# A change to a kernel

A Trainium2 kernel in raw Bass. Each change is traced through the code before it is run; then its result is given, and at the end why.

## The inputs

From the reference program:

~~~python
D_MODEL = 1024
BATCH = 1
SEQ = 256
DEPTH = 2
CTX_LEN = 256
GRID_W = 64
GLA_HEADS = 4
GLA_KEY = D_MODEL // 2
GLA_VAL = D_MODEL
GLA_DK = GLA_KEY // GLA_HEADS
GLA_DV = GLA_VAL // GLA_HEADS
GLA_GATE_RANK = 16
GLA_TAU = 16.0
GLA_CHUNK = 64
MLA_HEADS = D_MODEL // 128
MLA_Q_RANK = 3 * D_MODEL // 8
MLA_KV_RANK = D_MODEL // 4
MLA_NOPE = 128
MLA_ROPE = 64
MLA_V = 128
MLA_SCALE = (MLA_NOPE + MLA_ROPE) ** -0.5
ROPE_F = MLA_ROPE // 4
ROPE_BASE = 10000.0
Q_BLOCK = 128
CONV_CH = D_MODEL
CONV_WIDTH = 31
D_FF = 128 * ((8 * D_MODEL // 3 + 127) // 128)
FFN_CONV_WIDTH = 3
DN_ALPHA = (2.0 * DEPTH) ** 0.25
DN_BETA = (8.0 * DEPTH) ** -0.25
NORM_EPS = 1e-6
IN_SPLITS = (GLA_KEY, GLA_KEY, GLA_VAL, GLA_VAL, GLA_GATE_RANK, GLA_GATE_RANK,
             MLA_Q_RANK, MLA_KV_RANK, MLA_ROPE, 2 * CONV_CH, 3 * D_MODEL)
N_IN = sum(IN_SPLITS)
N_MIXERS = 4
HEAD_DIM = 64
N_HEADS = D_MODEL // HEAD_DIM
ROT_DIM = HEAD_DIM // 4
ROPE_THETA = 500000.0
N_HEADS_DIL = 8
def setup_inputs(seed=0):
    out = dict(first_inputs(seed))
    for name, value in second_inputs(seed + 1).items():
        if name != "x":
            out[name + "_2"] = value
    return out
def setup_inputs(seed=0):
    import zlib
    import numpy as np
    out = dict(_drawn_inputs(seed))
    spreads = {}
    factors = {'ctx': 7.696,
     'c_ctx': 4.781,
     'b_ada': 5.178,
     'b_in': 8.0,
     'gla_wa_f': 8.0,
     'gla_ba_f': 8.0,
     'gla_wa_b': 8.0,
     'gla_ba_b': 8.0,
     'gla_norm_g': 8.0,
     'mla_q_norm': 8.0,
     'mla_kv_norm': 8.0,
     'mla_wuq': 8.0,
     'mla_wukv': 3.214,
     'mla_wo': 2.933,
     'conv_db': 8.0,
     'conv_ln_g': 8.0,
     'conv_ln_b': 8.0,
     'ffn_db': 8.0,
     'g_ple_2': 7.563}
    for name, (base, spread) in spreads.items():
        noise = np.random.default_rng([zlib.crc32(name.encode()), seed]).standard_normal(out[name].shape)
        drawn = base * np.exp(spread * noise) if base else spread * noise
        out[name] = __import__('jax').numpy.asarray(drawn.astype(out[name].dtype))
    for name, factor in factors.items():
        out[name] = (out[name] * factor).astype(out[name].dtype)
    return out
~~~

## The kernel

This version passes the check below. Parts that the changes do not touch are left out, as marked.

~~~python
import math
from contextlib import ExitStack
import numpy as np
import concourse.bass as bass
from concourse import mybir
F32 = mybir.dt.float32
F32R = mybir.dt.float32r
U8 = mybir.dt.uint8
I32 = mybir.dt.int32
ALU = mybir.AluOpType
ACT = mybir.ActivationFunctionType
AX = mybir.AxisListType.X
P = 128
D = 1024
KD = D // P
SEQ = 256
# ... lines 17 to 107 left out
class Plan:
# ... lines 109 to 112 left out
        self.strand, self.pool, self.turn = "gemm", None, {}
        self.on("gemm", *range(BANKS))
        self.first, self.count, self.chunk0 = {}, {}, {}
        self.units, self.unit_at, self.split_after = [], {}, {}
        self.narrow, self.narrow_done, self.narrow_first, self.narrow_after = [], [], {}, {}
# ... lines 118 to 121 left out
        self.first[name], self.count[name] = len(self.tile_at), n
# ... lines 123 to 130 left out
    def tiles(self, name, n):
        self.reserve(name, n)
        for j in range(n):
            self.place(self.first[name] + j)
# ... lines 135 to 158 left out
        self.narrow_first[name] = len(self.narrow)
# ... lines 160 to 180 left out
    def last(self, name):
        return self.first[name] + self.count[name] - 1
def build(nc, a, consts, late_consts, masks, const_at, out):
# ... lines 184 to 206 left out
    X, AH, AL, WH, WL, b_at = area(
# ... lines 208 to 223 left out
    XT, _ = area(g_at, ("token_rows", [P, 4, D]))
# ... lines 225 to 268 left out
    QK, V2, C2, PTK, P2, CS, SN, _ = area(
# ... lines 270 to 273 left out
    PW, _ = area(b_at + KD * 1024, ("ple_add", [P, KD, SEQ]))
# ... lines 275 to 284 left out
    RS, RSP, EPSC = GR[:, 0:SEQ], GR[:, SEQ:512], RSC[:, 2:3]
# ... lines 286 to 289 left out
    def unit_slot(u):
        first, branch, mix_out, up, late = (pl.unit_at[pl.first[name]] for name in ("co0.0", "co0.1", "wout0", "up0", "co1.0"))
# ... lines 292 to 342 left out
    pl = Plan()
# ... lines 344 to 353 left out
        pl.gemm(name, [(cols_chunk(w, c0), ends) for c0 in c0s], lambda i: split)
# ... lines 355 to 411 left out
    def window_tiles(l):
        win = W["w_in"][l].rearrange("(t p) n -> p t n", p=P)
        for items in window[l]:
            for what, *of in items:
# ... lines 416 to 418 left out
                elif what == "a":
                    m = of[0]
# ... lines 421 to 493 left out
    for l in range(2):
# ... lines 495 to 519 left out
        else:
            wd = W["w_in_dil_2"][0]
            pl.on("gemm", 0, 1, 2, 3)
            pl.narrow_gemm("dqk", [(cols_chunk(wd, g * 1536 + c), (1, 1)) for g in range(3)
# ... lines 524 to 544 left out
        pl.tiles(f"mpost{l}", 1)
        pl.tiles(f"fpre{l}", 1)
        wo = W["w_ff_out_2"][l].rearrange("(t p) n -> p t n", p=P)
        for h in range(2):
            pl.on("gemm", 0, 1, 2, 3)
# ... lines 550 to 562 stand in the diff
    pl.tiles("xout", 4)
    pe_done = {"gemm": nc.alloc_semaphore("pe_done"), "side": nc.alloc_semaphore("side_done")}
    bank_free = [nc.alloc_semaphore(f"bank_free{b}") for b in range(BANKS)]
    ring_in = [nc.alloc_semaphore(f"ring_in{s}") for s in range(RING)]
    events = {}
    def ev(name):
        if name not in events:
            events[name] = nc.alloc_semaphore(name)
        return events[name]
    def done(t):
        strand, count = pl.tile_at[t]
        return pe_done[strand], count
    def made(t):
        return pe_done[pl.tile_at[t][0]], 1
    def freed(t):
        return bank_free[pl.tile_bank[t]], pl.tile_use[t]
    def free(t):
        return bank_free[pl.tile_bank[t]], 1
    def bank(t, n0=0, n1=512):
        return PS[:, pl.tile_bank[t], n0:n1]
# ... lines 583 to 609 left out
    F, N = pl.first, pl.count
# ... lines 611 to 623 left out
        tiles = [("co", q) for q in range(2, 16)] + [("mo", m) for m in range(KD)]
# ... lines 625 to 632 left out
    core = ExitStack()
    block = core.enter_context(nc.Block())
    @block.sync
    def _(sp):
        for i, c in enumerate((a["c"][0], a["c_ctx"])):
            sp.dma_start(CT[:, i, :], c.rearrange("(t p) -> p t", p=P), allow_slow_non_contiguous=True).then_inc(ev("c_in"), 16)
        def small_loads(n):
            if n == 0:
                sp.dma_start(CN[:, :], consts).then_inc(ev("consts_in"), 16)
                for t in range(2):
                    sp.dma_start(XT[:, t, :], a["x"][0, t * P:(t + 1) * P, :]).then_inc(ev("tokens_in"), 16)
                    sp.dma_start(XT[:, 2 + t, :], a["ctx"][0, t * P:(t + 1) * P, :]).then_inc(ev("tokens_in"), 16)
            if n == pl.chunk0["gr0"] + 1:
                sp.dma_start(TD.rearrange("p a n -> p (a n)")[:, 0:masks.shape[1]], masks).then_inc(ev("masks_in"), 16)
            for l in range(2):
                if n == pl.chunk0[f"gr{l}"]:
                    if l:
                        sp.wait_ge(*done(pl.last("down0")))
                    sp.dma_start(BV[:, :], a["b_in"][l, C_V:C_V + D].partition_broadcast(P))\
                        .then_inc(ev("v_bias_in"), 16)
            if n == pl.chunk0["sqk"] + RING:
                sp.wait_ge(*done(pl.last("ln2_1")))
                sp.dma_start(C2[:, :], late_consts).then_inc(ev("late_in"), 16)
                sp.dma_start(CS[:, :].bitcast(I32), a["positions_2"][0].partition_broadcast(P))\
                    .then_inc(ev("late_in"), 16)
            for l in range(2):
                if n == (pl.chunk0["sqk"] + RING if l == 0 else pl.chunk0["ffin1.0"]):
                    if l:
                        sp.wait_ge(*done(F["pt0"]))
                    for t in range(2):
                        sp.dma_start(P2[:, t, :], a["p_2"][l, 0, t * P:(t + 1) * P, :]).then_inc(ev("ple_in"), 16)
        for n, loads in enumerate(pl.loads):
            small_loads(n)
            if n >= RING:
                if n - RING in pl.split_after:
                    sp.wait_ge(ev("w_lo"), pl.split_after[n - RING])
                elif n - RING in pl.narrow_after:
                    for v in range(pl.narrow_after[n - RING] - 2, pl.narrow_after[n - RING]):
                        sp.wait_ge(*low_made(v))
                else:
# ... lines 673 to 683 stand in the diff
        w = part(c, (0, kt, n))
        if kt == KD:
            return c, w[:, :, j * P:(j + 1) * P], KD
        half = (kt + 1) // 2
# ... lines 688 to 697 left out
    def _(pool):
# ... lines 699 to 715 left out
        pool.dma_start(XD, X[:, :, :].rearrange("p k n -> p (k n)")).then_inc(ev("x_saved"), 16)
        pool.wait_ge(ev("x_saved"), 16)
        pool.wait_ge(*done(pl.last("mo0.6")))
        pool.dma_start(X[:, :, :].rearrange("p k n -> p (k n)"), XD).then_inc(ev("x_back"), 16)
        pool.wait_ge(*done(pl.last("down0")))
# ... lines 721 to 723 left out
    def _(pe):
# ... lines 725 to 729 left out
        def parts(t, n, ready, tokens=None):
# ... lines 731 to 734 left out
            for tok in range(tokens or 1):
                for k in range(KD):
                    if ready:
                        ready(k)
                    for w, x in ((wh, AH), (wh, AL), (wl, AH)):
                        first, last = k == 0 and w is wh and x is AH, k == KD - 1 and w is wl
                        if tokens:
                            mm = pe.matmul(bank(t, tok * P, tok * P + P), x[:, k, tok * P:(tok + 1) * P], w[:, k, :],
                                           start=first, stop=last)
                        else:
                            mm = pe.matmul(bank(t, 0, n), w[:, k, :], x[:, k, 0:n], start=first, stop=last)
# ... lines 746 to 760 left out
        def value_rows(l):
            for c in range(4):
# ... lines 763 to 766 left out
                for half in range(2):
                    start_tile(t + half)
                    for j in range(2):
                        tok = slice((2 * half + j) * P, (2 * half + j + 1) * P)
# ... lines 771 to 829 left out
        def cols(name, kt, opnd, n, ready=None, after=lambda i: None, skip=0):
            c, t, seen = pl.chunk0[name] + skip // 2, F[name] + skip, 0
            while t <= pl.last(name):
# ... lines 833 to 872 left out
        def squares(t):
            ready = counter("squares", KD)
            def add(m):
                if m < 0:
                    return
                if m == 0:
                    start_tile(t)
                ready(m)
                mm = pe.matmul(bank(t, 0, SEQ), cn("ones"), SQ2[:, m, :], start=m == 0, stop=m == KD - 1)
                if m == KD - 1:
                    mm.then_inc(*made(t))
            return add
# ... lines 885 to 933 left out
        def narrow_down(l, ready):
            for m in range(KD):
# ... lines 936 to 938 left out
                for j in range(4):
                    v = pl.narrow_first[f"down{l}"] + 4 * m + j
                    pe.wait_ge(*low_made(v))
                    for i in range(narrow_weights(v)[2]):
                        if m == 0:
                            ready(k)
                        first, last = k == 0, k == FT1 - 1
# ... lines 946 to 954 left out
        def narrow_deep(name, half, ready, add=None):
            for m in range(KD):
                t = F[f"{name}.{half}"] + m
                start_tile(t)
                out = bank(t, 0, SEQ)
                for j in range(2):
                    v = pl.narrow_first[f"{name}.{half}"] + 2 * m + j
                    pe.wait_ge(*low_made(v))
                    for k in range(KD):
                        if m == 0:
                            ready(KD * j + k)
                        mm = thrice(out, v, k, HN[:, KD * j + k, :], j + k == 0, j == 1 and k == KD - 1)
                    mm.then_inc(*made(t))
                if add:
                    add(m - 1)
            if add:
                add(KD - 1)
# ... lines 972 to 1011 left out
        def turn(t, pairs):
            start_tile(t)
            for i, src in enumerate(pairs):
                mm = pe.transpose(bank(t, i * P, i * P + P), src, cn("ident"))
            mm.then_inc(*made(t))
# ... lines 1017 to 1025 left out
        def counter(name, n):
            n0 = counters.get(name, 0)
            counters[name] = n0 + n
            return lambda k: pe.wait_ge(ev(name), n0 + k + 1)
# ... lines 1030 to 1168 left out
        for l in range(2):
# ... lines 1170 to 1314 left out
            narrow_down(l, counter("ffn_h", FT1))
            last_added(F[f"ln2_{l}"], n, SQG if l else SQA)
        for l in range(2):
            if l == 0:
                run(narrow_cols("sqk", a_ready(), squares(F["mpre0"]), 3))
# ... lines 1320 to 1325 left out
                def logits(p):
# ... lines 1327 to 1329 left out
                    for j in range(2):
                        r = slice(64 * j, 64 * j + 64)
# ... lines 1332 to 1336 left out
                for p in range(9):
                    if p < 8:
                        t = F[f"sc{p}"]
                        start_tile(t)
                        counter("failures", 1)(0)
# ... lines 1342 to 1349 left out
                    if p:
                        t = F[f"so{p - 1}"]
                        start_tile(t)
                        counter("stick_exp", 1)(0)
# ... lines 1354 to 1364 left out
                add = squares(F["mpost0"])
                cols("b2out0", KD, B2, SEQ, lambda k: pe.wait_ge(*freed(F[f"so{k}"])), lambda i: add(i - 1))
            else:
                def rotated(i):
                    t = F["drot"] + i
                    start_tile(t)
                    pe.wait_ge(*freed(F["dqk"] + i))
                    pe.matmul(bank(t, 0, SEQ), cn("rot_partial"), QK[:, i, :], start=True, stop=True).then_inc(*made(t))
                for i, _ in enumerate(narrow_cols("dqk", a_ready(), squares(F["mpre1"]), 4)):
# ... lines 1374 to 1382 left out
                def dscores(u):
                    h, qt = u // 2, u % 2
                    r = slice(64 * (h % 2), 64 * (h % 2) + 64)
# ... lines 1386 to 1407 left out
                for u in range(17):
                    if u < 16:
                        counter("probs", 1)(0)
                        for jt in range(u % 2 + 1):
                            turn(F[f"d.t{u}"] + jt,
# ... lines 1413 to 1418 left out
                    pe.wait_ge(*freed(F[f"d.v{u}"]))
                add = squares(F["mpost1"])
                cols("b2out1", 4, B2, SEQ, None, lambda i: add(i - 1))
            add(KD - 1)
# ... lines 1423 to 1431 stand in the diff
            w = part(c, (0, 2, D))
            for m in range(KD):
                start_tile(t)
                for k in range(2):
                    mm = pe.matmul(bank(t, 0, SEQ), w[:, k, m * P:(m + 1) * P], PTK[:, k, :], start=k == 0, stop=k == 1)
# ... lines 1437 to 1446 stand in the diff
    def gla_parts(c, s, c0):
        return c[:, :, c0:c0 + SEQ].rearrange("p h (n w) -> p h n w", w=2 * s)
    def e_parts(n, s):
        return level_e(n).rearrange("p h (n w) -> p h n w", w=2 * s)
    def halves(d, s):
        return (slice(s, 2 * s), slice(0, s)) if d == 0 else (slice(0, s), slice(s, 2 * s))
    a_stages = ["m0", "f0", "m1", "f1", "s0", "t0", "u0", "s1", "t1", "u1"]
    a_before = [None, "mo0.6", "up0", "mo1.6", "up1", "sv", "ffin0.1", "pg0", "dv", "ffin1.1"]
    @block.scalar
    def _(act):
        def op(dst, src, f, inc, **kw):
            act.activation(dst, src, f, **kw).then_inc(*inc)
# ... lines 1459 to 1473 left out
        def split(u):
# ... lines 1475 to 1480 left out
            op(unit_parts(u)[0], w, ACT.Copy, (ev("w_hi"), 1))
# ... lines 1482 to 1488 left out
        def narrow(u, more=3):
            while n_narrow[0] <= u + more and narrow_near(n_narrow[0], u):
                v = n_narrow[0]
                n_narrow[0] += 1
                c, w, kn = narrow_weights(v)
                act.wait_ge(ring_in[c % RING], ring_count[c])
                if v >= 4:
                    act.wait_ge(pe_done["gemm"], pl.narrow_done[v - 4])
                op(NH[:, v % 4, 0:kn, :], w, ACT.Copy, (ev("narrow_hi"), 1))
        def square(m):
            op(SQ2[:, m, :], X[:, m, 0:SEQ], ACT.Square, (ev("squares"), 1))
        def high(g, m):
            op(AN[:, m, 0:SEQ], X[:, m, 0:SEQ], ACT.Copy, (ev("n_hi"), 1), scale=vec(g, m))
        def operand2(k, g, t, x_made, first):
            act.wait_ge(*done(pl.last(a_before[k])))
            for m in range(KD):
# ... lines 1505 to 1510 stand in the diff
            act.wait_ge(*done(t))
            own(x, bank(t, 0, SEQ), ACT.Ln, scale=1.0 / D, bias=EPSC)
            op(x, x, ACT.Exp, free(t), scale=-0.5)
        def ahead(t):
# ... lines 1515 to 1517 left out
        def modulated(dst, m, n_segs):
            for s in range(n_segs):
                i = slice(s * SEQ, (s + 1) * SEQ)
                ins = act.activation(dst[:, i], X[:, m, i], ACT.Identity, scale=GS[:, m, s:s + 1],
                                     bias=BS[:, m, s:s + 1])
            return ins
        def operand(k, l, what, n_segs):
            def one(m):
                if m == 0:
                    act.wait_ge(*done(pl.last(a_before[k])))
                modulated(AF[:, m, :], m, n_segs).then_inc(ev("operand_a"), 1)
            return one
        def operand_split(l):
            hi = AN[:, :, 0:SEQ] if l else AH
            def one(m):
                if m == 0:
                    act.wait_ge(*done(pl.last(a_before[2 * l + 1])))
# ... lines 1535 to 1538 left out
                op(hi[:, m, :], TD[:, m % 2, 0:toks(l)], ACT.Copy, (ev("a_hi"), 1))
# ... lines 1540 to 1548 left out
        def residual(name, l, what, n, sq, old, meanwhile={}):
            def square(m):
                act.wait_ge(ev("resid_sum"), x_sum[0] + m + 1)
                if m == 0 and old is not None:
                    act.wait_ge(*done(old))
                op(sq[:, m, 0:n], X[:, m, 0:n], ACT.Square, (ev("resid_sq"), 1))
            for m in range(KD):
# ... lines 1556 to 1561 left out
                for s in segs(l):
                    i = slice(s * SEQ, (s + 1) * SEQ)
                    ins = act.activation(TA[:, m % 2, i], bank(t, s * SEQ, (s + 1) * SEQ), ACT.Copy,
                                         scale=mod(l, what, m, s))
                ins.then_inc(*free(t))
                if m:
                    square(m - 1)
            square(KD - 1)
# ... lines 1570 to 1579 left out
        def rescale(l, g, b, m, n):
            op(X[:, m, 0:n], X[:, m, 0:n], ACT.Identity, (ev("x_ready"), 1), scale=vec(f"{g}{l}", m),
               bias=vec(f"{b}{l}", m))
        def scaled(l, g, b, n, then):
            root(TD[:, 3, 0:n])
            for m in range(KD):
                act.wait_ge(ev("normed"), normed[0] + 1)
                op(X[:, m, 0:n], X[:, m, 0:n], ACT.Identity, (ev("x_ready"), 1), scale=vec(f"{g}{l}", m),
# ... lines 1588 to 1602 left out
        def ada_rows(l, b):
# ... lines 1604 to 1609 left out
            for j in range(4):
                r = slice(32 * j, 32 * j + 2)
                ins = act.activation(AR[r, b % 4, :], bank(t, 0, P)[r, :], ACT.Copy)
# ... lines 1613 to 1630 left out
        def gla_item(l, what, of):
            if what == "ada":
                ada_slot()
            elif what == "g":
                m, t = of[0], F[f"conv{l}.{of[0]}"] + 1
# ... lines 1636 to 1643 left out
        def gla(l):
            n_steps = 16 * len(sets[l])
            def rectangles(l, c0, i):
                s, d = STEPS[i]
                for b in range(2):
# ... lines 1649 to 1653 left out
                    for g in range(0, P, 2 * s):
                        queries, keys = (slice(g + h.start, g + h.stop) for h in halves(d, s))
                        ins = act.activation(AT[keys, b, :, b * P + queries.start:b * P + queries.stop],
                                             src[keys, :, queries], ACT.Copy)
# ... lines 1658 to 1665 left out
            for n_step in range(n_steps):
# ... lines 1667 to 1684 left out
                if i == 15 and c0 == 0:
                    for d, cum in enumerate((CF, CB)):
                        act.wait_ge(*done(pl.last(f"ga{l}.{c0}.{12 + d}")))
# ... lines 1688 to 1704 left out
        for l in range(2):
            n = toks(l)
            if l == 0:
                act.wait_ge(*done(pl.last("vec")))
            else:
                act.wait_ge(*done(pl.last("down0")))
            act.wait_ge(ev("gate_w_in"), 96 * (l + 1))
            if l:
                act.wait_ge(*done(pl.last("ln2_0")))
            else:
                act.wait_ge(*done(pl.last("xin")))
# ... lines 1716 to 1753 left out
            act.wait_ge(*freed(pl.last(f"v{l}")))
# ... lines 1755 to 1786 left out
            def latent(m):
# ... lines 1788 to 1791 left out
                if m == 0:
                    act.wait_ge(*done(pl.last(f"gs{l}.0")))
# ... lines 1794 to 1853 left out
            def filler(name, q):
                if name == "mo":
                    if q == 0:
                        act.wait_ge(*done(pl.last(f"co{l}.7")))
# ... lines 1858 to 1863 left out
            def mla_high(h):
                for v in (u for u in range(n_units) if mla_unit(u)[0] == h):
                    act.wait_ge(*freed(F[f"m{l}.v{v}"]))
                op(mla_halves(l, h)[0], (B if l else QN)[:, h, 0:n], ACT.Copy, (ev("mla_hi"), 1))
            exps(0)
            exps(1)
            for u in range(0, n_units, 2):
                nk = 512 - sets[l][u // 16]
                for j in range(2):
# ... lines 1873 to 1876 left out
                    op(PT[:, j, 0:nk], bank(t, 0, nk), ACT.Copy, free(t))
# ... lines 1878 to 1889 left out
            for m in range(KD):
# ... lines 1891 to 1894 left out
                op(out_halves(l, m)[0], G[:, m, 0:n], ACT.Copy, (ev("out_hi"), 1))
            assert l or ada_seen[0] == 3 * len(ada_late)
            up, up1 = pl.unit_at.get(F[f"up{l}"]), pl.narrow_first["up1"]
# ... lines 1898 to 1902 left out
            residual(f"wout{l}", l, 2, n, SQB, pl.last(f"mo{l}.7"),
# ... lines 1904 to 1923 left out
            def hidden_high(m):
                act.wait_ge(ev("ffn_full"), FT1 * l + m + 1)
                op(H2N[:, m, 0:n], TD[:, 2 * (m % 2) + 1, 0:n], ACT.Copy, (ev("ffn_hi"), 1))
            for i in range(2 * FT1):
# ... lines 1928 to 1937 left out
                op(UP[:, 2 * half + m % 2, 0:len(segs(l)), 1:1 + SEQ],
                   bank(t, 0, n).rearrange("p (s n) -> p s n", n=SEQ), ACT.Copy, free(t))
# ... lines 1940 to 1954 left out
            if l == 0:
                down = pl.narrow_first["down0"]
# ... lines 1957 to 1963 left out
                residual(f"down{l}", l, 5, n, SQA, pl.last("up0"), {m: (lambda m=m: wide_weights(m)) for m in range(KD)})
# ... lines 1965 to 1968 left out
        resid2 = [0]
        act.wait_ge(ev("eps_set"), 1)
        def rows_scaled(name):
            for i in range(N[name]):
                t = F[name] + i
                narrow(pl.narrow_first[name] + 2 * i + 1, 2)
                act.wait_ge(*done(t))
                for k in range(2):
                    ins = act.activation(V2[:, k, i * 256:(i + 1) * 256], bank(t, k * 256, k * 256 + 256), ACT.Copy,
                                         scale=RSC[:, k:k + 1])
                ins.then_inc(*free(t))
        for l in range(2):
            def updated(m):
                act.wait_ge(ev("resid2"), resid2[0] + m + 1)
            if l == 0:
                down, queries = pl.narrow_first["down1"], pl.narrow_first["sqk"]
# ... lines 1985 to 1990 left out
                residual("down1", 1, 5, SEQ, SQG, pl.last("wout1"),
                         {m: (lambda m=m: down_weights(m)) for m in range(KD)})
                narrow(queries + 3, 0)
                def trunk(m):
                    if m == 0:
                        act.wait_ge(*done(pl.last(a_before[4])))
                        act.wait_ge(*freed(pl.last("ln2_1")))
                    high("mpre0", m)
                    square(m)
                scaled(1, "l2g", "l2b", SEQ, trunk)
                deviation2(RS, F["mpre0"])
                for i in range(16):
                    narrow(pl.narrow_first["sqk"] + i, 4 if i < 2 else 3)
                t = F["rc0"]
                act.wait_ge(*done(t))
                op(RSC[:, 0:2], bank(t, 0, 2), ACT.Copy, free(t))
# ... lines 2007 to 2017 left out
                for p in range(8):
                    if p + 1 < 8:
                        softplus(p + 1)
                    act.wait_ge(ev("stick_arg"), p + 1)
# ... lines 2022 to 2033 stand in the diff
                act.wait_ge(*freed(t))
                rows_scaled("dv")
                def dexp(u):
                    nk = 384 * (u % 2 + 1)
# ... lines 2038 to 2043 left out
                for u in range(16):
                    if u < 15:
                        dexp(u + 1)
                    for jt in range(u % 2 + 1):
                        t = F[f"d.t{u}"] + jt
                        act.wait_ge(*done(t))
# ... lines 2050 to 2056 stand in the diff
                    narrow(pl.narrow_first[f"ffin{l}.0"] + ahead2[m], 0)
                if m == KD - 1:
                    log_table()
                act.wait_ge(*done(t))
                if m == 0:
                    act.wait_ge(*freed(F[f"mpre{l}"]))
                    act.wait_ge(ev("resid2"), resid2[0])
# ... lines 2064 to 2069 stand in the diff
                for m in range(16):
                    narrow(pl.narrow_first[f"ffin{l}.{h}"] + m, 4)
                    act.wait_ge(*freed(F[f"ffin{l}.{h}"] + m))
                    if m == 0 and h:
                        act.wait_ge(pe_done["gemm"], pl.narrow_done[pl.narrow_first[f"ffout{l}.0"] + 15])
                    op(HN[:, m, 0:SEQ], TD[:, 2 + m % 2, 0:SEQ], ACT.Square, (ev("ff_hi"), 1))
                    op(TD[:, 2 + m % 2, 0:SEQ], TD[:, 2 + m % 2, 0:SEQ], ACT.Square, (ev("ff_full"), 1))
                def both(m):
                    t = F[f"ffout{l}.{h}"] + m
                    if h:
                        act.wait_ge(*freed(t))
                        op(SQ2[:, m, :], Y[:, m, :], ACT.Square, (ev("squares"), 1))
                    else:
                        act.wait_ge(*done(t))
                        if m == 0:
                            act.wait_ge(*done(F[f"fpre{l}"]))
                            act.wait_ge(ev("resid2"), resid2[0])
# ... lines 2087 to 2105 stand in the diff
                if m < KD - 1:
                    narrow(pl.narrow_first[f"pg{l}"] + m, 4)
                act.wait_ge(*freed(t))
                if m >= 2:
                    act.wait_ge(ev("resid2"), resid2[0] + m - 1)
                op(TA[:, 2 + m % 2, 0:SEQ], TA[:, m % 2, 0:SEQ], ACT.Sigmoid, (ev("ple_sig"), 1))
                if m >= 2 and l == 0:
                    if m == 2:
                        act.wait_ge(*freed(F["ple0"]))
                    square(m - 2)
            if l == 0:
                updated(6)
                square(6)
                act.wait_ge(*done(pl.last(a_before[7])))
                for m in range(KD - 1):
                    high("mpre1", m)
                log_table()
                updated(KD - 1)
                high("mpre1", KD - 1)
                square(KD - 1)
            resid2[0] += KD
# ... lines 2127 to 2133 stand in the diff
        def own(ins):
            n_own[0] += 1
            ins.then_inc(ev("dve_chain"), 1)
            dve.wait_ge(ev("dve_chain"), n_own[0])
        tt, stt, ts = dve.tensor_tensor, dve.scalar_tensor_tensor, dve.tensor_scalar
        def operand_a():
            for m in range(KD):
                dve.wait_ge(*freed(F["xin"] + m))
                for s in range(2):
                    i = slice(s * SEQ, (s + 1) * SEQ)
                    ins = ts(AF[:, m, i], X[:, m, i], mod(0, 1, m, s), mod(0, 0, m, s), ALU.mult, ALU.add)
# ... lines 2145 to 2170 left out
        def merge(name, n, first, kept=False):
            for m in range(KD):
# ... lines 2173 to 2175 left out
                dst = G if first else TD
                d = m if first else 0
# ... lines 2178 to 2180 left out
                if not first:
# ... lines 2182 to 2186 left out
        def narrow(u, more=3):
            while n_narrow[0] <= u + more and narrow_near(n_narrow[0], u):
                v = n_narrow[0]
                n_narrow[0] += 1
                _, w, kn = narrow_weights(v)
                dve.wait_ge(ev("narrow_hi"), v + 1)
                tt(NL[:, v % 4, 0:kn, :], w, NH[:, v % 4, 0:kn, :].bitcast(F32), ALU.subtract).then_inc(ev("narrow_lo"), 1)
# ... lines 2194 to 2210 left out
        def residual(name, n, sq, meanwhile=lambda m: None):
            def squares(m):
                r_sq[0] += 1
                if m:
                    dve.wait_ge(ev("resid_sq"), r_sq[0])
                    ins = tt(TD[:, 1, 0:n], sq[:, 0, 0:n] if m == 1 else TD[:, 1, 0:n], sq[:, m, 0:n], ALU.add)
                    if m < KD - 2:
                        own(ins)
                    else:
                        ins.then_inc(ev("ln_sum"), 1)
            if r_sum[0]:
                dve.wait_ge(ev("x_ready"), r_sum[0])
            for m in range(KD):
# ... lines 2224 to 2227 left out
                stt(X[:, m, 0:n], X[:, m, 0:n], ALPHA, TA[:, m % 2, 0:n], ALU.mult, ALU.add)\
                    .then_inc(ev("resid_sum"), 1)
                dve.wait_ge(ev("resid_sum"), r_sum[0])
                if 0 < m < KD - 1:
                    ins = tt(TD[:, 0, 0:n], X[:, 0, 0:n] if m == 1 else TD[:, 0, 0:n], X[:, m, 0:n], ALU.add)
# ... lines 2233 to 2236 left out
                if m:
                    squares(m - 1)
# ... lines 2239 to 2247 left out
        def layer_norm(t, n, then=lambda m: None):
            def centred(m):
                own(tt(X[:, m, 0:n], X[:, m, 0:n], TD[:, 2, 0:n], ALU.subtract))
# ... lines 2251 to 2254 left out
            for m in range(KD):
                if m >= 2:
                    centred(m)
                tt(X[:, m, 0:n], X[:, m, 0:n], TD[:, 3, 0:n], ALU.mult).then_inc(ev("normed"), 1)
# ... lines 2259 to 2275 left out
        for i in range(KD):
            t = F["xin"] + i
            dve.wait_ge(*done(t))
            dve.tensor_copy(X[:, i, :], bank(t)).then_inc(*free(t))
# ... lines 2280 to 2306 left out
        for l in range(2):
# ... lines 2308 to 2389 left out
            if l:
                dve.wait_ge(*done(pl.last("up0")))
# ... lines 2392 to 2432 left out
            def diff(n_step):
                c0, (s, d) = sets[l][n_step // 16], STEPS[n_step % 16]
                if n_step >= 4:
                    dve.wait_ge(*done(pl.last(f"ga{l}.{sets[l][(n_step - 4) // 16]}.{(n_step - 4) % 16}")))
# ... lines 2437 to 2640 left out
            up1 = pl.narrow_first["up1"]
# ... lines 2642 to 2700 left out
            else:
                down, up_last = pl.narrow_first["down0"], pl.unit_at[pl.last("up0")]
# ... lines 2703 to 2725 left out
            def down_weights(m):
                for j in range(4):
                    narrow(pl.narrow_first[f"down{l}"] + 4 * m + j, 4 if 4 * m + j < 28 else 0)
                if l and m == KD - 1:
                    narrow(pl.narrow_first["sqk"] + 2, 0)
# ... lines 2731 to 2734 left out
        resid2 = [0]
        n_operand = [0]
        def operand2(g, m):
            n_operand[0] += 1
            dve.wait_ge(ev("n_hi"), n_operand[0])
            stt(AN[:, m, SEQ:512], X[:, m, 0:SEQ], vec(g, m), AN[:, m, 0:SEQ].bitcast(F32), ALU.mult,
# ... lines 2741 to 2747 stand in the diff
                    dve.wait_ge(*freed(F[name] + m))
                    own(stt(TD[:, m % 2, 0:SEQ], Y[:, m, :], vec(g, m), RSP, ALU.mult, ALU.mult))
# ... lines 2750 to 2757 stand in the diff
                    operand2("mpre0", m)
                    if m == KD - 2:
                        narrow(pl.narrow_first["sqk"] + 3, 0)
                layer_norm(F["ln2_1"], SEQ, trunk)
            else:
                for m in range(KD):
                    operand2("mpre1", m)
            if l == 0:
                def queries(i):
                    t = F["sqk"] + i
                    narrow(pl.narrow_first["sqk"] + i, 4 if i < 2 else 3)
# ... lines 2769 to 2771 left out
                    tt(QK[:, i, :], bank(t, 0, SEQ), RS, ALU.mult).then_inc(*free(t))
# ... lines 2773 to 2795 left out
                for i in range(N["sv"]):
                    narrow(pl.narrow_first["sv"] + 2 * i + 1, 2)
# ... lines 2798 to 2811 left out
                def outputs(p):
                    t = F[f"so{p}"]
                    dve.wait_ge(*done(t))
                    if p == 0:
                        dve.wait_ge(*done(pl.last("wout1")))
# ... lines 2817 to 2825 left out
            else:
                def rotated(i):
                    rotate(F["drot"] + i, QK[:, i, :], CS[:, :], SN[:, :], "rope_d", i % 2)
                for i in range(24):
                    narrow(pl.narrow_first["dqk"] + i, 4 if i < 2 else 3)
                    if i == 0:
                        scale(F["mpre1"])
                        dve.wait_ge(ev("tables"), 2)
                        tt(SN[:, :], SN[:, :], RS, ALU.mult)
                        own(tt(CS[:, :], CS[:, :], RS, ALU.mult))
# ... lines 2836 to 2839 left out
                for i in range(N["dv"]):
                    narrow(pl.narrow_first["dv"] + 2 * i + 1, 2)
                def dmax(u):
# ... lines 2843 to 2846 left out
                    for jt in range(qt + 1):
                        t = F[f"d.s{u}"] + jt
                        c = slice(jt * 384, jt * 384 + 384)
# ... lines 2850 to 2856 left out
                def dvalue(u):
                    h, qt = u // 2, u % 2
                    t = F[f"d.v{u}"]
                    r = slice(64 * (h % 2), 64 * (h % 2) + 64)
# ... lines 2861 to 2864 left out
                for u in range(16):
# ... lines 2866 to 2869 left out
                       ALU.mult).then_inc(ev("probs"), 1)
                    if u + 2 < 16:
                        dmax(u + 2)
                    if u >= 2:
# ... lines 2874 to 2881 stand in the diff
                    dve.wait_ge(ev("ff_full"), FT2 * l + 16 * h + m + 1)
                    tt(HN[:, m, SEQ:512], TD[:, 2 + m % 2, 0:SEQ], HN[:, m, 0:SEQ].bitcast(F32),
                       ALU.subtract).then_inc(ev("ff_h"), 1)
                for m in range(16):
                    t = F[f"ffin{l}.{h}"] + m
                    x = TD[:, 2 + m % 2, 0:SEQ]
                    narrow(pl.narrow_first[f"ffin{l}.{h}"] + m, 3 if m else 4)
# ... lines 2889 to 2891 left out
                    if m >= 2:
                        dve.wait_ge(ev("ff_h"), FT2 * l + 16 * h + m - 1)
                    if m == 0 and h == 0:
                        scale(F[f"fpre{l}"])
                    stt(x, bank(t, 0, SEQ), 0.0, RS, ALU.max, ALU.mult).then_inc(*free(t))
                low_half(15)
                def both(m):
                    t = F[f"ffout{l}.1"] + m
                    dve.wait_ge(*done(t))
                    dve.wait_ge(*freed(F[f"ffout{l}.0"] + m))
                    tt(Y[:, m, :], bank(t, 0, SEQ), Y[:, m, :], ALU.add).then_inc(*free(t))
                for i in range(16):
                    narrow(pl.narrow_first[f"ffout{l}.{h}"] + i)
                    if h and i >= 2 and i % 2 == 0:
# ... lines 2906 to 2913 stand in the diff
                own(tt(TD[:, m % 2, 0:SEQ], PW[:, m, :], TA[:, 2 + m % 2, 0:SEQ], ALU.mult))
                resid2[0] += 1
                tt(X[:, m, 0:SEQ], X[:, m, 0:SEQ], TD[:, m % 2, 0:SEQ], ALU.add).then_inc(ev("resid2"), 1)
                dve.wait_ge(ev("resid2"), resid2[0])
            for m in range(KD):
                t = F[f"pg{l}"] + m
                if m == 0:
                    narrow(pl.narrow_first[f"pg{l}"], 4)
                dve.wait_ge(*done(t))
                if m == 0:
                    scale(F[f"ple{l}"])
                tt(TA[:, m % 2, 0:SEQ], bank(t, 0, SEQ), RS, ALU.mult).then_inc(*free(t))
                if m:
                    add_row(m - 1)
                    if m < KD - 1:
                        narrow(pl.narrow_first[f"pg{l}"] + m, 4)
# ... lines 2930 to 2954 left out
~~~

## The check

Each version is built for the chip and then run in the instruction-level simulator with its race detector on. The run must end, and the outputs must be finite and agree with the reference within bounds. A version can fail by a data race, a semaphore race, a deadlock, NaN or inf, wrong values, a read of memory that it has not written, or a refusal by the build. The simulator fills memory that was never written with NaN and refuses most reads of bytes that still belong to an earlier tile.

## Change 1, to the kernel above

~~~diff
--- before.py
+++ after.py
@@ -550,13 +550,14 @@
             pl.narrow_gemm(f"ffin{l}.{h}", [(cols_chunk(W["w_ff_in_2"][l], c), (1, 1))
                                             for c in range(h * 2048, h * 2048 + 2048, 256)], "cols")
             pl.on("gemm", 4, 5, 6)
+            if h:
+                pl.tiles(f"pt{l}", 1)
             pl.narrow_gemm(f"ffout{l}.{h}", [([((0, 16, P), wo[:, 16 * h:16 * h + 16, m * P:(m + 1) * P])],
                                               (0, 1)) for m in range(KD)], "cols")
         pl.on("side", 7)
         pl.tiles(f"fpost{l}", 1)
         pl.tiles(f"ple{l}", 1)
         pl.on("gemm", *range(7))
-        pl.tiles(f"pt{l}", 1)
         wp = W["w_ple_2"][l].rearrange("(t p) n -> p t n", p=P)
         pl.gemm(f"pw{l}", [([((0, 2, D), wp)], 8)])
         pl.narrow_gemm(f"pg{l}", [(cols_chunk(W["w_ple_gate_2"][l], c), (1, 1)) for c in range(0, D, 256)], "cols")
@@ -673,11 +674,12 @@
                     sp.wait_ge(pe_done["gemm"], pl.chunk_at[n - RING])
             for spec, src in loads:
                 sp.dma_start(part(n, spec), src).then_inc(ring_in[n % RING], 16)
-        for t in range(2):
-            for h in range(2):
-                sp.wait_ge(*freed(F["xout"] + 2 * t + h))
-            sp.dma_start(out[0, t * P:(t + 1) * P, :], XT[:, t, :]).then_inc(ev("stored"), 16)
-        sp.wait_ge(ev("stored"), 32)
+        for h in range(2):
+            for t in range(2):
+                sp.wait_ge(*freed(F["xout"] + 2 * h + t))
+                c = slice(512 * h, 512 * h + 512)
+                sp.dma_start(out[0, t * P:(t + 1) * P, c], XT[:, t, c]).then_inc(ev("stored"), 16)
+        sp.wait_ge(ev("stored"), 64)
     def narrow_weights(v):
         c, j = pl.narrow[v]
         _, kt, n = pl.loads[c][0][0]
@@ -1423,9 +1425,9 @@
             run(narrow_cols(f"ffin{l}.0", a_ready(), squares(F[f"fpre{l}"]), 2))
             narrow_deep(f"ffout{l}", 0, counter("ff_h", 16))
             run(narrow_cols(f"ffin{l}.1"))
-            narrow_deep(f"ffout{l}", 1, counter("ff_h", 16), squares(F[f"fpost{l}"]))
             pe.wait_ge(ev("ple_in"), 32 * (l + 1))
             turn(F[f"pt{l}"], [P2[:, tok, j * P:(j + 1) * P] for j in range(2) for tok in range(2)])
+            narrow_deep(f"ffout{l}", 1, counter("ff_h", 16), squares(F[f"fpost{l}"]))
             c, t = pl.chunk0[f"pw{l}"], F[f"pw{l}"]
             arrived(c)
             pe.wait_ge(*freed(F[f"pt{l}"]))
@@ -1437,10 +1439,10 @@
                 mm.then_inc(*made(t))
                 t += 1
             run(narrow_cols(f"pg{l}", a_ready(), squares(F[f"ple{l}"])))
-        pe.wait_ge(ev("resid2"), 2 * 3 * KD)
-        for t in range(2):
-            for h in range(2):
-                turn(F["xout"] + 2 * t + h, [X[:, 4 * h + m, t * P:(t + 1) * P] for m in range(4)])
+        for h in range(2):
+            pe.wait_ge(ev("resid2"), 2 * 3 * KD - 4 * (1 - h))
+            for t in range(2):
+                turn(F["xout"] + 2 * h + t, [X[:, 4 * h + m, t * P:(t + 1) * P] for m in range(4)])
     def mod(l, what, m, s):
         i = 8 * what + m
         return MOD[:, l, i, s:s + 1]
@@ -1505,6 +1507,8 @@
                 x_made(m)
                 high(g, m)
                 square(m)
+                if m == 1:
+                    narrow(first, 3)
             narrow(first, 4)
             deviation2(RS, t)
         def deviation2(x, t):
@@ -2022,12 +2026,16 @@
                     x = XS[:, p % 2, :, :]
                     op(x, x, ACT.Exp, (ev("stick_exp"), 1))
             else:
-                deviation2(RS, F["mpre1"])
                 for i in range(24):
                     t = F["dqk"] + i
-                    narrow(pl.narrow_first["dqk"] + i, 4 if i < 2 else 3)
+                    if i >= 2:
+                        narrow(pl.narrow_first["dqk"] + i)
                     act.wait_ge(*done(t))
                     op(QK[:, i, :], bank(t, 0, SEQ), ACT.Copy, free(t))
+                    if i < 2:
+                        narrow(pl.narrow_first["dqk"] + i, 4)
+                    if i == 1:
+                        deviation2(RS, F["mpre1"])
                 t = F["rc1"]
                 act.wait_ge(*done(t))
                 op(RSC[:, 0:2], bank(t, 0, 2), ACT.Copy, free(t))
@@ -2050,7 +2058,7 @@
                         if u >= 2:
                             act.wait_ge(*done(F[f"d.v{u - 2}"]))
                         op(PDT[:, u % 2, jt * 384:(jt + 1) * 384], bank(t, 0, 384), ACT.Copy, free(t))
-            ahead2 = {5: 0, 6: 1, 7: 3}
+            ahead2 = {5: 0, 6: 1}
             for m in range(KD):
                 t = F[f"b2out{l}"] + m
                 if m in ahead2:
@@ -2064,6 +2072,7 @@
                 op(SQ2[:, m, :], bank(t, 0, SEQ), ACT.Square, (ev("squares"), 1))
                 op(Y[:, m, :], bank(t, 0, SEQ), ACT.Copy, free(t))
             deviation2(RSP, F[f"mpost{l}"])
+            narrow(pl.narrow_first[f"ffin{l}.0"], 2)
             operand2(5 + 3 * l, f"fpre{l}", F[f"fpre{l}"], updated, pl.narrow_first[f"ffin{l}.0"])
             resid2[0] += KD
             for h in range(2):
@@ -2087,19 +2096,31 @@
                         op(Y[:, m, :], bank(t, 0, SEQ), ACT.Copy, free(t))
                 for i in range(16):
                     narrow(pl.narrow_first[f"ffout{l}.{h}"] + i)
+                    if h and i == 2:
+                        t = F[f"pt{l}"]
+                        act.wait_ge(*done(t))
+                        op(PTK[:, :, :], bank(t).rearrange("p (k n) -> p k n", k=2), ACT.Copy, free(t))
                     if i >= 2 and i % 2 == 0:
                         both(i // 2 - 1)
                 both(KD - 1)
             deviation2(RSP, F[f"fpost{l}"])
-            narrow(pl.narrow_first[f"pg{l}"], 3)
-            t = F[f"pt{l}"]
-            act.wait_ge(*done(t))
-            op(PTK[:, :, :], bank(t).rearrange("p (k n) -> p k n", k=2), ACT.Copy, free(t))
+            narrow(pl.narrow_first[f"pg{l}"], 2)
+            def ple_rows(*of):
+                for m in of:
+                    t = F[f"pw{l}"] + m
+                    act.wait_ge(*done(t))
+                    op(PW[:, m, :], bank(t, 0, SEQ), ACT.Copy, free(t))
+            ple_rows(0, 1)
+            act.wait_ge(*done(pl.last(a_before[6 + 3 * l])))
             for m in range(KD):
-                t = F[f"pw{l}"] + m
-                act.wait_ge(*done(t))
-                op(PW[:, m, :], bank(t, 0, SEQ), ACT.Copy, free(t))
-            operand2(6 + 3 * l, f"ple{l}", F[f"ple{l}"], updated, pl.narrow_first[f"pg{l}"])
+                updated(m)
+                high(f"ple{l}", m)
+                square(m)
+                ple_rows(*((2, 3), (4,), (5,), (6,), (7,), (), (), ())[m])
+                if m == 1:
+                    narrow(pl.narrow_first[f"pg{l}"], 3)
+            narrow(pl.narrow_first[f"pg{l}"], 4)
+            deviation2(RS, F[f"ple{l}"])
             resid2[0] += KD
             for m in range(KD):
                 t = F[f"pg{l}"] + m
@@ -2127,7 +2148,7 @@
         for i in range(4):
             t = F["xout"] + i
             act.wait_ge(*done(t))
-            op(XT[:, i // 2, i % 2 * 512:i % 2 * 512 + 512], bank(t), ACT.Copy, free(t))
+            op(XT[:, i % 2, i // 2 * 512:i // 2 * 512 + 512], bank(t), ACT.Copy, free(t))
     @block.vector
     def _(dve):
         n_own = [0]
@@ -2741,7 +2762,8 @@
                 ALU.subtract).then_inc(ev("operand_a"), 1)
         def scale(t):
             dve.wait_ge(*freed(t))
-        def post(t, name, g, g2):
+        def post(t, name, g, g2, first):
+            narrow(first, 1)
             dve.wait_ge(*freed(t))
             for m in range(KD + 1):
                 if m < KD:
@@ -2750,8 +2772,12 @@
                     resid2[0] += 1
                     tt(X[:, m, 0:SEQ], X[:, m, 0:SEQ], TD[:, m % 2, 0:SEQ], ALU.add).then_inc(ev("resid2"), 1)
                     dve.wait_ge(ev("resid2"), resid2[0])
+                if m == 0:
+                    narrow(first, 2)
                 if m:
                     operand2(g2, m - 1)
+                if m == 4:
+                    narrow(first, 3)
         for l in range(2):
             if l == 0:
                 def trunk(m):
@@ -2874,8 +2900,7 @@
                         dvalue(u - 2)
                 dvalue(14)
                 dvalue(15)
-            narrow(pl.narrow_first[f"ffin{l}.0"] + 3, 0)
-            post(F[f"mpost{l}"], f"b2out{l}", f"mpost{l}", f"fpre{l}")
+            post(F[f"mpost{l}"], f"b2out{l}", f"mpost{l}", f"fpre{l}", pl.narrow_first[f"ffin{l}.0"])
             for h in range(2):
                 def low_half(m):
                     dve.wait_ge(ev("ff_hi"), FT2 * l + 16 * h + m + 1)
@@ -2906,8 +2931,7 @@
                         both(i // 2 - 1)
                 if h:
                     both(KD - 1)
-            narrow(pl.narrow_first[f"pg{l}"], 3)
-            post(F[f"fpost{l}"], f"ffout{l}.1", f"fpost{l}", f"ple{l}")
+            post(F[f"fpost{l}"], f"ffout{l}.1", f"fpost{l}", f"ple{l}", pl.narrow_first[f"pg{l}"])
             def add_row(m):
                 dve.wait_ge(*freed(F[f"pw{l}"] + m))
                 dve.wait_ge(ev("ple_sig"), KD * l + m + 1)
~~~

### Trace

1. The diff, in order.
 - Plan: tile `pt{l}` moves from the pool `range(7)` to banks 4, 5, 6, ahead of `ffout{l}.1`.
 - sync: four half-row stores of XT; `stored` goes to 64.
 - PE: the `pt` transpose comes before `narrow_deep(..., 1, ...)`; the `xout` transposes run by column half, with waits at `resid2` 44 and 48.
 - ACT: `operand2` gains `narrow(first, 3)` at m == 1. `deviation2(RS, mpre1)` moves behind dqk tile 1. `ahead2` loses 7:3, and `narrow(first, 2)` follows. The PTK copy moves into the ffout.1 loop. PW copies are spread through the `ple` operand loop. XT indices are swapped.
 - DVE: `post` takes `first` and narrows +1, +2, +3 in pieces.

2. Do plan order and PE order still agree? The plan places ffin.1, `pt`, ffout.1, then pw and pg. PE runs `run(narrow_cols(f"ffin{l}.1"))`, `turn(F[f"pt{l}"], ...)`, `narrow_deep(..., 1, ...)`, then pw. The counts on `pe_done["gemm"]` match.

3. Can `pt` jam banks 4 to 6? Let `pt` take bank a, ffout.1 m=0 b, m=1 c, m=2 a again. Tiles `pt`, 0 and 1 follow ffout.0 tiles, which ACT frees in `both` for h=0 before it reaches h=1. Tile 2 needs ACT's `free(t)` of `pt`, issued at i == 2. Before that, ACT narrows up to v = ffout+5, which waits `narrow_done` of ffout+1, and that belongs to m=0. PE completes m=0 without the `pt` release. Therefore ACT reaches the copy, bank a is freed and m=2 proceeds. No cycle.

4. Is P2 loaded before the earlier transpose? PE keeps `pe.wait_ge(ev("ple_in"), 32 * (l + 1))`. The loads are issued at chunk sqk+RING for l=0 and at the first ffin1.0 chunk for l=1, both before ffout{l}.1 is loaded. The reload still waits `done(F["pt0"])`, which now comes earlier. PTK for l=1 is written after ACT has waited for every pw0 tile, so PE's reads of the old PTK are finished. The exact addresses in the `area` call are left out; its printed list puts PTK between C2 and P2, with P2 loaded well before this phase.

5. Narrow weights for `post`, with first = ffin. ACT makes +0 at m=5, +1 at m=6, then +2 after `deviation2(RSP, ...)`. DVE `narrow(first, 1)` needs +1. Its `narrow(first, 2)` follows the residual of m=0, with +2 requiring nothing from `post`. At m=4 DVE needs +3; ACT makes it after `x_made(1)`, and DVE has published residuals 0 to 4 by then. Slot +3 waits `narrow_done[first-1]`, an earlier gemm. At the end ACT's +4 waits PE's first tile; DVE goes on issuing `operand2` through m=7, so that tile receives its operands.

6. The same for first = pg. ACT makes up to +2 before the PW copies. The earlier code needed up to +3 at that point, before any pw tile was freed, so the new demand is smaller. +3 comes at m=1 and DVE asks for it at m=4. DVE's later `narrow(pg, 4)` meets ACT's trailing `narrow(pg, 4)`.

7. Can the spread PW copies lock PE? ACT frees pw 0 and 1, then 2 and 3 at m=0, 4 at m=1, up to 7 at m=4. Eight pw tiles on seven banks: the eighth waits for the first, already freed. The pw matmuls depend on `freed(pt)` and the chunk, not on `post`. ACT's wait for pw 3 at m=0 therefore ends, and `high` for m=1 follows. The original wait `done(pl.last(a_before[6 + 3 * l]))` remains before the first `high`. DVE's `add_row` still waits `freed(pw+m)`, so PW has its writer. PW is written from PSUM by ACT, a legal path.

8. Does moving `deviation2(RS, mpre1)` starve anyone? pg has eight narrow tiles, and ACT's last call there is `narrow(pg+6, 4)`, up to pg+10 = dqk+2. So dqk+0, +1, +2 can be made ahead; +3 now comes only after `done(dqk0)`. Suspicion: if the argument 4 of `narrow_cols` meant four tiles in lockstep, dqk0 would need +3 and ACT would hang. The old order tests this: ACT waited `done(mpre1)` before making +3, so the squares finished on PE with at most +2. A lockstep of four tiles with the squares among them would have hung the passing version. The generator's body is left out, yet that old order makes lockstep of four improbable; with dqk0 and dqk1 finished in turn, ACT makes +3, +4 and +5 and then meets mpre1.

9. DVE in that stretch: `narrow(dqk, 4)` waits for ACT's +4, made after dqk0. `scale(F["mpre1"])` waits for the later `deviation2`. The dqk copies into QK do not read RS. `scale` stands before DVE multiplies SN and CS by RS, so the new RS is not missed. dqk tiles are freed by ACT alone, and PE can go on to mpre1 without DVE.

10. Output. PE waits `resid2` ≥ 44, meaning columns m = 0 to 3 of the last layer are stored, since DVE adds rows in order and waits for each. It transposes X[:, 0..3] while DVE writes X[:, 4..7]: disjoint. Tile F+2h+t is copied by ACT with i = 2h+t into row t, columns 512h on; sync waits that same tile and stores that same slice. Four stores of 16 make 64.

11. ACT may now write XT while DVE finishes PW, TA and TD. XT starts at `g_at`, and G is used together with TA and TD in `merge`; PW starts at `b_at + KD * 1024`. The printed lines show no overlap. PE's pg matmuls precede the transposes; the Trainium skill (TensorE page) states that matmuls complete in program order, so `done(xout)` also covers their reads.

12. Weighing. No printed line yields a race, a cycle or a mismatched index. The riskiest changes are the dqk order in step 8, supported by the old wait for mpre1 ahead of +3, and the early XT write, supported by the separate G and B regions. Left-out `narrow_cols` and `area` lines leave some doubt. The forecast is a pass.

Verdict before the run: it passes the check (chance of passing: 80 in 100).

### Result

The version passed the check. It also gave the right result on a Trainium2 chip.

## Why change 1 passed

A near version failed with a data race:

~~~text
RaceCondition: Single-core race (core 0)
WRITE(token_rows_77) without proper synchronization with prior op READ(token_rows_77) that updates stored to 16, but this WRITE only waited on stored >= 0. The prior op is SDMA packets on HWDGE queue of SP (qSPDynamicHW) engines 0,1,2,3,4,5,6,7,8,9,10,11,12,13,14,15 (#416 on engine 0).
Prior Instruction I-1083 :  SP DMACopy wait:S[bank_free6]>=148 out=[dt.float32@out_0_dram_set:[[1024, 128], [1, 1024]]] in=[dt.float32@token_rows_77_set:[[4096, 128], [1, 1024]]] queue=qSPDynamicHW mode=Copy oob_is_err=True cce_op=AluOpType.bypass single_packet=False ant_dge_precooked=True  update:S[stored]+=16
[cut]
~~~

From that version to this one:

~~~diff
--- before.py
+++ after.py
@@ -675,9 +675,10 @@
             for spec, src in loads:
                 sp.dma_start(part(n, spec), src).then_inc(ring_in[n % RING], 16)
-        for t in range(2):
-            for h in range(2):
-                sp.wait_ge(*freed(F["xout"] + 2 * t + h))
-            sp.dma_start(out[0, t * P:(t + 1) * P, :], XT[:, t, :]).then_inc(ev("stored"), 16)
-        sp.wait_ge(ev("stored"), 32)
+        for h in range(2):
+            for t in range(2):
+                sp.wait_ge(*freed(F["xout"] + 2 * h + t))
+                c = slice(512 * h, 512 * h + 512)
+                sp.dma_start(out[0, t * P:(t + 1) * P, c], XT[:, t, c]).then_inc(ev("stored"), 16)
+        sp.wait_ge(ev("stored"), 64)
     def narrow_weights(v):
         c, j = pl.narrow[v]
~~~

The result most easily breaks at the final stores. ACT now fills XT by column half: `XT[:, i % 2, i // 2 * 512:i // 2 * 512 + 512]` makes tile 0 row block 0, left half; tile 1 row block 1, left half; tile 2 row block 0, right half; tile 3 row block 1, right half. The sync loop follows the same map: it waits `freed(F["xout"] + 2 * h + t)` and stores only `XT[:, t, c]`, the 512 columns of that tile. No store reads bytes that a later copy writes, and `stored` reaches 4 × 16 = 64.

The near version kept the old loop. For row block 0 it waited for tiles 0 and 1, then stored all of `XT[:, t, :]`. The message shows that DMA, the first store (it takes `stored` to 16), reading 1024 columns of `token_rows_77`, while a later write waited only on `stored >= 0`. The write is not printed, but by ACT's line the only copy into row block 0 after tiles 0 and 1 is that of tile 2, into columns 512 to 1023. The second store comes after tiles 2 and 3, so it is covered.

The deciding rule comes from the code and the message: a store may read only bytes whose writers it has waited for. Before change 1, tiles 0 and 1 were the two halves of row block 0, which protected the whole-row store.

The trace in hindsight. The forecast was right. Step 10 decided it: i = 2h+t, the same wait and the same slice, with 44 = 48 − 4 and 4 × 16 = 64, all correct on recount. The near run confirms that this pairing matters.

Step 3 recounts: `narrow(ffout+2)` reaches v = +5, whose wait is on +1, part of m=0. Step 8 recounts: `narrow(pg+6, 4)` reaches pg+10, which is dqk+2.

Step 8 rested on the left-out body of `narrow_cols`, and steps 4 and 11 on left-out `area` lines; the pass shows no hang and no race there under the simulator, and the chip run gave right values.

To carry over. When the order in which an engine fills a buffer is changed, recheck every store from it: each DMA must wait for the writers of all the bytes it reads, or be cut to the bytes already waited for.
